# A change to a kernel

A Trainium2 kernel in Tile for eight cores. Each change is traced through the code before it is run; then its result is given, and at the end why.

## The inputs

From the reference program:

~~~python
D_MODEL = 2048
BATCH = 1
SEQ = 512
DEPTH = 1
D_MIX = D_MODEL
ATT_WIDTH = D_MIX // 2
ATT_HEADS = 16
ATT_HEAD_DIM = ATT_WIDTH // ATT_HEADS
DILATED_PATTERNS = ((128, 1), (512, 4), (2048, 16))
GLA_WIDTH = D_MIX - ATT_WIDTH
GLA_HEADS = 4
GLA_KEY_WIDTH = GLA_WIDTH // 2
GLA_DK = GLA_KEY_WIDTH // GLA_HEADS
GLA_DV = GLA_WIDTH // GLA_HEADS
GLA_GATE_RANK = 16
GLA_GATE_NORM = 16.0
GLA_CHUNK = 64
REL_BUCKETS = 32
REL_MAX_DIST = 1024
EPS = 1e-6
NEG_INF = -1e30
PROJ_SIZES = (ATT_WIDTH, ATT_WIDTH, ATT_WIDTH, ATT_WIDTH,
              GLA_KEY_WIDTH, GLA_KEY_WIDTH, GLA_WIDTH, GLA_WIDTH,
              GLA_GATE_RANK, GLA_GATE_RANK)
PROJ_COLS = int(sum(PROJ_SIZES))
PROJ_SPLITS = [int(s) for s in np.cumsum(PROJ_SIZES)[:-1]]
kernel_name = "hybrid_dilated_attn_gla_block"
_drawn_inputs = setup_float32
def setup_float32(seed: int = 0) -> dict:
    key = jax.random.key(0)
    ks = jax.random.split(key, 14)
    f32 = jnp.float32
    x = jax.random.normal(ks[0], (BATCH, SEQ, D_MODEL), f32)
    c = jax.random.normal(ks[1], (BATCH, D_MODEL), f32)
    w_cond = jax.random.normal(ks[2], (DEPTH, D_MODEL, 3 * D_MODEL), f32) * (0.5 * D_MODEL ** -0.5)
    b_cond = jax.random.normal(ks[3], (DEPTH, 3 * D_MODEL), f32) * 0.02
    w_in = jax.random.normal(ks[4], (DEPTH, D_MODEL, PROJ_COLS), f32) * (D_MODEL ** -0.5)
    gla_gate_up_fwd = jax.random.normal(ks[5], (DEPTH, GLA_GATE_RANK, GLA_KEY_WIDTH), f32) * (GLA_GATE_RANK ** -0.5)
    gla_gate_bias_fwd = jax.random.normal(ks[6], (DEPTH, GLA_KEY_WIDTH), f32) * 0.01
    gla_gate_up_bwd = jax.random.normal(ks[7], (DEPTH, GLA_GATE_RANK, GLA_KEY_WIDTH), f32) * (GLA_GATE_RANK ** -0.5)
    gla_gate_bias_bwd = jax.random.normal(ks[8], (DEPTH, GLA_KEY_WIDTH), f32) * 0.01
    gla_norm_gain = 1.0 + 0.02 * jax.random.normal(ks[9], (DEPTH, GLA_WIDTH), f32)
    rel_bias = jax.random.normal(ks[10], (REL_BUCKETS, ATT_HEADS), f32) * 0.5
    w_out = jax.random.normal(ks[11], (DEPTH, D_MIX, D_MODEL), f32) * (D_MIX ** -0.5)
    final_gain = 1.0 + 0.02 * jax.random.normal(ks[12], (D_MODEL,), f32)
    return {"x": x, "c": c, "w_cond": w_cond, "b_cond": b_cond, "w_in": w_in,
            "gla_gate_up_fwd": gla_gate_up_fwd, "gla_gate_bias_fwd": gla_gate_bias_fwd,
            "gla_gate_up_bwd": gla_gate_up_bwd, "gla_gate_bias_bwd": gla_gate_bias_bwd,
            "gla_norm_gain": gla_norm_gain, "rel_bias": rel_bias, "w_out": w_out,
            "final_gain": final_gain}
def setup_float32(seed=0):
    import zlib
    import numpy as np
    out = dict(_drawn_inputs(seed))
    spreads = {}
    factors = {'b_cond': 3.817,
     'gla_gate_up_fwd': 3.991,
     'gla_gate_bias_fwd': 49.709,
     'gla_gate_up_bwd': 3.325,
     'gla_gate_bias_bwd': 42.043,
     'gla_norm_gain': 29.018,
     'rel_bias': 5.499,
     'final_gain': 8.358}
    for name, (base, spread) in spreads.items():
        noise = np.random.default_rng([zlib.crc32(name.encode()), seed]).standard_normal(out[name].shape)
        drawn = base * np.exp(spread * noise) if base else spread * noise
        out[name] = __import__('jax').numpy.asarray(drawn.astype(out[name].dtype))
    for name, factor in factors.items():
        out[name] = (out[name] * factor).astype(out[name].dtype)
    return out
def setup_inputs():
    return {k: jnp.asarray(v).astype(jnp.bfloat16) for k, v in setup_float32(0).items()}
~~~

## The kernel

This version passes the check below.

~~~python
import numpy as np
import ml_dtypes
from concourse import mybir
import concourse.bass as bass
BF = mybir.dt.bfloat16
F32 = mybir.dt.float32
U16 = mybir.dt.uint16
ACT = mybir.ActivationFunctionType
ALU = mybir.AluOpType
GROUP = [list(range(8))]
EPS = 1e-6
def input_shard_spec():
    return {}
def _bucket(rel):
    n = np.abs(rel)
    large = 8 + (np.log(np.maximum(n, 1) / 8) / np.log(1024 / 8) * 8).astype(np.int32)
    large = np.minimum(large, 15)
    return np.where(rel > 0, 16, 0) + np.where(n < 8, n, large)
def _constants():
    delta = np.arange(1024) - 511
    bucket = _bucket(delta)
    onehot = np.zeros((32, 1024), np.float32)
    onehot[bucket, np.arange(1024)] = 1.0
    count = (np.abs(delta) <= 64).astype(np.int32)
    count += (delta % 4 == 0) & (np.abs(delta) <= 256)
    count += delta % 16 == 0
    logc = np.where(count > 0, np.log(np.maximum(count, 1)), -1e30).astype(np.float32)
    j = np.arange(128)[:, None]
    i = np.arange(128)[None, :]
    bf = ml_dtypes.bfloat16
    tri = np.stack([np.eye(128), np.eye(128)[::-1], j <= i, j >= i, (j - i) % 64 == 0], axis=1).astype(bf)
    return onehot.astype(bf), np.stack([logc, logc]), tri
def kernel(tc, ins, outs):
    nc = tc.nc
    onehot_d, logc_d, tri_d = [nc.inline_tensor(a, name=n) for a, n in zip(_constants(), ("onehot", "logc", "tri"))]
    fdram = nc.dram_tensor("fdram", [2, 2, 1024], BF)
    x = ins["x"][0]
    wc = ins["w_cond"][0].rearrange("(p j) n -> p j n", j=16)
    wi = ins["w_in"][0].rearrange("(k p) n -> p k n", p=128)
    wo_d = ins["w_out"][0].rearrange("(k p) n -> p k n", p=128)
    out = outs[0][0]
    pid = nc.sync.partition_id()
    pidg = nc.gpsimd.partition_id()
    pidv = nc.vector.partition_id()
    nc.scalar.preload_act_table_set("natural_log_exp_and_others")
    def after(a, b, kind=mybir.DependencyClass.Sync):
        tc.add_manual_dep(a.ins, b.ins.name, mybir.DependencyInfo(kind, mybir.DependencyReason.DATA), reason="pace")
    def order(a, b):
        after(a, b, mybir.DependencyClass.NoSync)
    with tc.sbuf_pool(name="sb", bufs=1) as sb, tc.psum_pool(name="ps", bufs=2) as ps:
        def T(shape, dt, name, bufs=1, tag=None):
            return sb.tile(shape, dt, name=name, bufs=bufs, tag=tag or name)
        def acc(shape, name):
            return ps.tile(shape, F32, name=name, tag="acc", bufs=4)
        def sps(shape, name):
            return ps.tile(shape, F32, name=name, tag="s", bufs=2)
        def trp(shape, name):
            return ps.tile(shape, BF, name=name, tag="tr", bufs=2)
        fl = T([2, 2, 1024], F32, "fl", tag="hT")
        xab = [T([128, 8, 4, 2, 64], BF, f"xab{i}", tag=f"xab{i}") for i in range(2)]
        mod = T([128, 8, 4], F32, "mod")
        ssg = T([128, 8, 4], F32, "ssg")
        aall = [T([128, 8, 128], BF, f"aall{b}") for b in range(4)]
        zall = [T([128, 8, 258], U16, f"zall{b}") for b in range(4)]
        x1 = T([128, 1024], BF, "x1")
        for h in range(2):
            nc.sync.dma_start(out=x1[h * 64:(h + 1) * 64, :], in_=x[bass.ds(pid * 64, 64), h * 1024:(h + 1) * 1024])
        tri = T([128, 5, 128], BF, "tri")
        nc.scalar.dma_start(out=tri[:], in_=tri_d[:, :, :])
        ident, flip = tri[:, 0, :], tri[:, 1, :]
        cT = T([128, 16], BF, "cT")
        nc.scalar.dma_start(out=cT[:], in_=ins["c"][0].rearrange("(p j) -> p j", j=16))
        wcs = T([128, 16, 512], BF, "wcs", tag="big")
        for h in range(4):
            js = slice(4 * h, 4 * h + 4)
            for lo, off in ((256, 0), (0, 2048)):
                nc.sync.dma_start(out=wcs[:, js, lo:lo + 256], in_=wc[:, js, bass.ds(pid * 256 + off, 256)])
        brow = T([1, 2, 256], BF, "brow")
        nc.gpsimd.dma_start(out=brow[:], in_=ins["b_cond"][0:1].rearrange("o (t n) -> o t n", t=3)[:, 0:2, bass.ds(pidg * 256, 256)])
        rel = T([32, 2], BF, "rel")
        nc.gpsimd.dma_start(out=rel[:], in_=ins["rel_bias"][:, bass.ds(pidg * 2, 2)])
        onehot = T([32, 1024], BF, "onehot")
        nc.gpsimd.dma_start(out=onehot[:], in_=onehot_d[:, :])
        logc = fl[:, 1]
        nc.gpsimd.dma_start(out=logc, in_=logc_d[:, :])
        up = T([33, 2, 128], BF, "up")
        nc.vector.memset(up[:], 0.0)
        ones = T([1, 1], BF, "ones")
        nc.vector.memset(ones[:], 1.0)
        zero4 = T([128, 4], BF, "zero4")
        nc.vector.memset(zero4[:], 0.0)
        epst = T([128, 1], F32, "epst")
        nc.vector.memset(epst[:], EPS)
        lns = T([128, 1], F32, "lns")
        nc.vector.memset(lns[:], float(np.log(128.0 ** -0.5)))
        nhalf = T([128, 4], F32, "nhalf")
        nc.vector.memset(nhalf[:], -0.5)
        lrT = T([33, 512], BF, "lrT")
        nc.vector.memset(lrT[32:33, :], 1.0)
        pair = T([128, 128], F32, "pair")
        nc.vector.tensor_copy(pair[:], tri[:, 4, :])
        ce = T([128, 16], F32, "ce")
        nc.scalar.activation(ce[:], cT[:], ACT.Exp, scale=-1.0)
        nc.vector.tensor_scalar_add(ce[:], ce[:], 1.0)
        nc.vector.reciprocal(ce[:], ce[:])
        sc = T([128, 16], BF, "sc")
        nc.vector.tensor_mul(sc[:], ce[:], cT[:])
        sq = T([128, 1024], BF, "sq")
        ssx = T([128, 1], F32, "ssx")
        rx = T([128, 1], F32, "rx")
        nc.scalar.activation(sq[:], x1[:], ACT.Square, accum_out=ssx[:])
        pss = sps([128, 1], "pss")
        nc.tensor.matmul(pss[:], pair[:], ssx[:], start=True, stop=True)
        nc.scalar.activation(rx[:], pss[:], ACT.Ln, bias=epst[:], scale=1.0 / 2048)
        nc.scalar.activation(rx[:], rx[:], ACT.Exp, scale=-0.5)
        xn = T([128, 1024], BF, "xn")
        nc.vector.tensor_scalar(xn[:], x1[:], rx[:], None, ALU.mult)
        xT1 = [T([128, 4, 128], BF, f"xT1{i}") for i in range(2)]
        for i in range(2):
            tp = trp([128, 4, 128], "tp")
            for j in range(4):
                itp = nc.tensor.transpose(tp[:, j, :], xn[:, (4 * i + j) * 128:(4 * i + j + 1) * 128], ident)
            if i == 0:
                nc.vector.tensor_copy(xT1[i][:], tp[:])
            else:
                nc.scalar.copy(xT1[i][:], tp[:])
        gqk = T([128, 8, 512], BF, "gqk")
        gall = T([128, 8, 512], BF, "gall")
        shared = [t[:] for t in (*xab, mod, gqk, ssg, gall, *aall, *zall)]
        with tc.collective(replica_groups=GROUP, shared_outs=shared, sems=14) as cc:
            sems = iter(cc.sems)
            def send(dst, srct):
                sem = next(sems)
                n = cc.remote_dma_broadcast_einops(dst, srct, remote_sem=sem, repeat="R p f -> S p R f")
                return lambda: cc.wait_inc(sem, n, acquire=[dst])
            rx0 = send(xab[0][:].rearrange("p r a b c -> p r (a b c)"), xT1[0][:].rearrange("p a b -> p (a b)"))
            pm = sps([128, 4], "pm")
            order(nc.tensor.matmul(pm[:], ident, zero4[:], start=True, stop=False, skip_group_check=True), itp)
            bro = [brow[:, 1, 0:128], brow[:, 1, 128:256], brow[:, 0, 0:128], brow[:, 0, 128:256]]
            for n in range(4):
                nc.tensor.matmul(pm[:, n:n + 1], bro[n], ones[:], start=False, stop=False, skip_group_check=True)
            for j in range(16):
                for n in range(4):
                    ipm = nc.tensor.matmul(pm[:, n:n + 1], wcs[:, j, n * 128:(n + 1) * 128], sc[:, j:j + 1],
                                     start=False, stop=(j == 15 and n == 3), skip_group_check=True)
            mod1 = T([128, 4], F32, "mod1")
            nc.vector.tensor_scalar_add(mod1[:, 0:2], pm[:, 0:2], 1.0)
            modi = nc.vector.tensor_copy(mod1[:, 2:4], pm[:, 2:4])
            rmod = send(mod[:], mod1[:])
            rx1 = send(xab[1][:].rearrange("p r a b c -> p r (a b c)"), xT1[1][:].rearrange("p a b -> p (a b)"))
            hcol = (pidg // 2) * 128
            nc.gpsimd.dma_start(out=up[0:16, 0, :], in_=ins["gla_gate_up_fwd"][0, :, bass.ds(hcol, 128)])
            nc.gpsimd.dma_start(out=up[16:32, 1, :], in_=ins["gla_gate_up_bwd"][0, :, bass.ds(hcol, 128)])
            nc.gpsimd.dma_start(out=up[32:33, 0, :], in_=ins["gla_gate_bias_fwd"][0:1, bass.ds(hcol, 128)])
            nc.gpsimd.dma_start(out=up[32:33, 1, :], in_=ins["gla_gate_bias_bwd"][0:1, bass.ds(hcol, 128)])
            rx0()
            rmod()
            rx1()
            def wload(name, off, gate=None):
                w = T([128, 16, 128], BF, name, tag="w", bufs=3)
                i = nc.sync.dma_start(out=w[:], in_=wi[:, :, bass.ds(off, 128)])
                if gate is not None:
                    after(i, gate)
                return w
            wT1 = T([128, 16, 160], BF, "wT1")
            for lo in (0, 4):
                for base in (lo, lo + 8):
                    ks = slice(base, base + 4)
                    i = nc.sync.dma_start(out=wT1[:, ks, 0:128], in_=wi[:, ks, bass.ds(pid * 128 + 5120, 128)])
                    after(i, modi)
                if lo == 0:
                    after(nc.sync.dma_start(out=wT1[:, :, 128:160], in_=wi[:, :, 7168:7200]), modi)
            wg1 = wload("wg1", (pid % 2) * 512 + (pid // 2) * 128 + 4096)
            waq = wload("waq", pid * 128)
            wak = wload("wak", pid * 128 + 1024)
            w2 = T([128, 2, 16, 128], BF, "w2", tag="xab1")
            wgg, wav = w2[:, 0], w2[:, 1]
            fsb = fl[:, 0]
            fh = T([2, 1024], BF, "fh", tag="D", bufs=2)
            flo = T([2, 1024], BF, "flo", tag="D", bufs=2)
            for hf in range(2):
                cols = slice(hf * 512, (hf + 1) * 512)
                pf = sps([2, 512], "pf")
                order(nc.tensor.matmul(pf[:], rel[:], onehot[:, cols], start=True, stop=True), ipm)
                order(nc.vector.tensor_add(fsb[:, cols], pf[:], logc[:, cols]), modi)
            nc.vector.tensor_copy(fh[:], fsb)
            nc.vector.tensor_tensor(flo[:], fsb, fh[:], ALU.subtract)
            nc.gpsimd.dma_start(out=fdram[:, 0, :], in_=fh[:])
            nc.gpsimd.dma_start(out=fdram[:, 1, :], in_=flo[:])
            KORDER = [k + 8 * h for k in range(8) for h in range(2)]
            hT = T([128, 16, 512], BF, "hT")
            for n, kt in enumerate(KORDER):
                src_ = xab[(kt % 8) // 4][:, :, kt % 4, kt // 8, :]
                dst = hT[:, kt, :].rearrange("p (r t) -> p r t", r=8)
                s1, s2 = mod[:, kt // 2, kt % 2:kt % 2 + 1], mod[:, kt // 2, 2 + kt % 2:3 + kt % 2]
                if n % 3 == 2:
                    nc.scalar.activation(dst, src_, ACT.Identity, bias=s2, scale=s1)
                else:
                    nc.vector.tensor_scalar(dst, src_, s1, s2, ALU.mult, ALU.add)
            wt = T([128, 512], BF, "wt")
            nc.vector.memset(wt[:], 0.0)
            wf = sps([128, 512], "wf")
            for n in range(10):
                order(nc.tensor.matmul(wf[:], wt[:, 0:128], wt[:], start=(n == 0), stop=(n == 9)), ipm)
            pT1 = [acc([128, 160], "pT1") for _ in range(4)]
            for n, kt in enumerate(KORDER):
                for b in range(4):
                    nc.tensor.matmul(pT1[b][:], hT[:, kt, b * 128:(b + 1) * 128], wT1[:, kt, :], start=(n == 0), stop=(n == 15))
            gv = T([128, 4, 128], BF, "gv")
            lr = T([128, 4, 32], BF, "lr")
            for b in range(4):
                nc.vector.tensor_copy(lr[:, b, :], pT1[b][:, 128:160])
                nc.scalar.copy(gv[:, b, :], pT1[b][:, 0:128])
            def colproj(w, p):
                for n, kt in enumerate(KORDER):
                    nc.tensor.matmul(p[:], w[:, kt, :], hT[:, kt, :], start=(n == 0), stop=(n == 15))
                return p
            pl = trp([32, 512], "pl")
            for b in range(4):
                nc.tensor.transpose(pl[:, b * 128:(b + 1) * 128], lr[:, b, :], ident)
            nc.vector.tensor_copy(lrT[0:32, :], pl[:])
            pzs = []
            for d in range(2):
                pz = acc([128, 512], "pz")
                nc.tensor.matmul(pz[:], up[:, d, :], lrT[:], start=True, stop=True)
                u = T([128, 512], F32, "u", bufs=2)
                nc.vector.tensor_scalar(u[:], pz[:], -1.0, 40.0, ALU.mult, ALU.min)
                nc.scalar.activation(u[:], u[:], ACT.Exp)
                nc.scalar.activation(u[:], u[:], ACT.Ln, bias=1.0)
                pzs.append((pz, u))
            fac = {}
            for d in range(2):
                pz, u = pzs[d]
                g = T([128, 512], F32, "g", bufs=2)
                nc.vector.scalar_tensor_tensor(g[:], pz[:], -1.0, u[:], ALU.mult, ALU.max)
                cs = T([128, 513], F32, f"cs{d}")
                nc.vector.memset(cs[:, 0:1], 0.0)
                nc.vector.tensor_tensor_scan(cs[:, 1:513], g[:], g[:], 0.0, ALU.add, ALU.bypass)
                C = cs[:, 1:513] if d == 0 else cs[:, 0:512]
                m = T([128, 4], F32, f"m{d}")
                nc.vector.tensor_copy(m[:], cs[:, 64:512:128])
                D = T([128, 4, 128], F32, "D", bufs=2)
                nc.vector.tensor_tensor(D[:], C.rearrange("p (c i) -> p c i", c=4), m[:].unsqueeze(2).to_broadcast([128, 4, 128]), ALU.subtract)
                sq_ = -1.0 / 16 if d == 0 else 1.0 / 16
                fq = T([128, 512], BF, f"fq{d}")
                fk = T([128, 512], BF, f"fk{d}")
                nc.scalar.activation(fk[:], D[:].rearrange("p c i -> p (c i)"), ACT.Exp, scale=-sq_)
                nc.scalar.activation(fq[:], D[:].rearrange("p c i -> p (c i)"), ACT.Exp, scale=sq_, bias=lns[:])
                dm = T([128, 3], F32, f"dm{d}")
                nc.vector.tensor_tensor(dm[:], m[:, 1:4], m[:, 0:3], ALU.subtract)
                f = T([128, 3], F32, f"f{d}")
                nc.scalar.activation(f[:], dm[:], ACT.Exp, scale=-1.0 / 16)
                fac[d] = (fq, fk, f)
            nc.sync.dma_start(out=wgg, in_=wi[:, :, bass.ds(pid * 128 + 6144, 128)])
            pg = colproj(wg1, sps([128, 512], "pg"))
            gqk1 = T([128, 512], BF, "gqk1")
            nc.scalar.copy(gqk1[:], pg[:])
            rgqk = send(gqk[:], gqk1[:])
            rgqk()
            Rall = T([128, 2, 2, 896], BF, "R", tag="xab0")
            nc.gpsimd.dma_start(out=Rall[:], in_=bass.AP(fdram, 0, [[1, 128], [1024, 4], [1, 896]]))
            pq = colproj(waq, acc([128, 512], "pq"))
            aq = T([128, 512], BF, "aq")
            iaq = nc.scalar.activation(aq[:], pq[:], ACT.Copy, scale=0.125)
            after(nc.sync.dma_start(out=wav, in_=wi[:, :, bass.ds(pid * 128 + 2048, 128)]), iaq)
            pk = colproj(wak, acc([128, 512], "pk"))
            ak = T([128, 512], BF, "ak")
            iak = nc.scalar.copy(ak[:], pk[:])
            wg = T([128, 16, 256], BF, "wg")
            after(nc.sync.dma_start(out=wg[:], in_=wc[:, :, bass.ds(pid * 256 + 4096, 256)]), iak)
            wo = T([128, 16, 256], BF, "wo")
            after(nc.sync.dma_start(out=wo[:], in_=wo_d[:, :, bass.ds(pid * 256, 256)]), iak)
            wag = wload("wag", pid * 128 + 3072, iak)
            bg = T([128, 256], BF, "bg")
            after(nc.sync.dma_start(out=bg[:], in_=ins["b_cond"][0:1, bass.ds(pid * 256 + 4096, 256)].to_broadcast([128, 256])), iak)
            gn = T([128, 128], BF, "gn")
            after(nc.sync.dma_start(out=gn[:], in_=ins["gla_norm_gain"][0:1, bass.ds(pid * 128, 128)].to_broadcast([128, 128])), iak)
            fg = T([128, 256], BF, "fg")
            after(nc.sync.dma_start(out=fg[:], in_=ins["final_gain"][bass.ds(pid * 256, 256)].unsqueeze(0).to_broadcast([128, 256])), iak)
            xs = T([128, 4, 256], BF, "xs")
            after(nc.sync.dma_start(out=xs[:], in_=x.rearrange("(b p) d -> p b d", p=128)[:, :, bass.ds(pid * 256, 256)]), iak)
            big2 = T([128, 8192], BF, "big2", tag="big")
            PTall = big2[:, 0:4096].rearrange("p (u k t) -> p u k t", u=8, k=4)
            Mall = big2[:, 4096:4096 + 3584].bitcast(F32).rearrange("p (h j) -> p h j", h=2)
            M = []
            for h in range(2):
                t = Mall[:, h]
                for hf in range(2):
                    cols = slice(hf * 448, (hf + 1) * 448)
                    pM = sps([128, 448], "pM")
                    nc.tensor.matmul(pM[:], flip, Rall[:, h, 0, cols], start=True, stop=False)
                    nc.tensor.matmul(pM[:], flip, Rall[:, h, 1, cols], start=False, stop=True)
                    nc.scalar.copy(t[:, cols], pM[:])
                M.append(t)
            PTs, rds = {}, {}
            def scores(b, h):
                hp = slice(h * 64, h * 64 + 64)
                s = sps([128, 512], "s")
                nc.tensor.matmul(s[:], aq[hp, b * 128:(b + 1) * 128], ak[hp, :], start=True, stop=True)
                sbt = T([128, 512], F32, "sbt", bufs=2)
                nm = T([128, 1], F32, "nm", bufs=4)
                i = nc.vector.tensor_tensor_reduce(sbt[:], s[:], M[h][:, 384 - 128 * b:896 - 128 * b], -1.0, 3e38, ALU.add, ALU.min, accum_out=nm[:])
                order(i, iqt[1])
                P = T([128, 512], BF, "P", bufs=2)
                den = T([128, 1], F32, "den", bufs=8)
                nc.scalar.activation(P[:], sbt[:], ACT.Exp, bias=nm[:], scale=-1.0, accum_out=den[:])
                ptp = trp([128, 512], "ptp")
                for k in range(4):
                    nc.tensor.transpose(ptp[:, k * 128:(k + 1) * 128], P[:, k * 128:(k + 1) * 128], ident)
                PT = PTall[:, 2 * b + h]
                if h == 0:
                    nc.vector.tensor_copy(PT.rearrange("p a b -> p (a b)"), ptp[:])
                else:
                    nc.scalar.copy(PT.rearrange("p a b -> p (a b)"), ptp[:])
                rd = T([128, 1], F32, "rd", bufs=8)
                nc.vector.reciprocal(rd[:], den[:])
                PTs[b, h], rds[b, h] = PT, rd
            p2 = pidv // 2 * 2
            o_ps = acc([128, 4, 128], "o_ps")
            qts, atts, Ss = {}, {}, {}
            iqt = []
            def gla_dir(d):
                fq, fk, f = fac[d]
                qt = T([128, 512], BF, f"qt{d}")
                kt_ = T([128, 512], BF, f"kt{d}")
                nc.vector.tensor_mul(kt_[:], gqk[:, bass.ds(p2 + 1, 1), :].rearrange("p a f -> p (a f)"), fk[:])
                iqt.append(nc.vector.tensor_mul(qt[:], gqk[:, bass.ds(p2, 1), :].rearrange("p a f -> p (a f)"), fq[:]))
                seq = [0, 1, 2] if d == 0 else [3, 2, 1]
                pt = trp([128, 4, 128], "pt")
                for c in seq:
                    nc.tensor.transpose(pt[:, c, :], kt_[:, c * 128:(c + 1) * 128], ident)
                kk = T([128, 4, 128], BF, f"kk{d}")
                lo = min(seq)
                nc.scalar.copy(kk[:, lo:lo + 3, :], pt[:, lo:lo + 3, :])
                pa = acc([128, 4, 128], "pa")
                for c in range(4):
                    cc_ = slice(c * 128, (c + 1) * 128)
                    nc.tensor.matmul(pa[:, c, :], kt_[:, cc_], qt[:, cc_], start=True, stop=True)
                att = T([128, 4, 128], BF, f"att{d}")
                nc.vector.scalar_tensor_tensor(att[:], pa[:], 3e38, tri[:, 2 + d:3 + d, :].to_broadcast([128, 4, 128]), ALU.min, ALU.mult)
                pkv = acc([128, 4, 128], "pkv")
                for c in seq:
                    nc.tensor.matmul(pkv[:, c, :], kk[:, c, :], gv[:, c, :], start=True, stop=True)
                S = T([128, 4, 128], BF, f"S{d}")
                U = None
                for n, c in enumerate(seq):
                    fi = c if d == 0 else c - 1
                    Un = T([128, 128], F32, "U", bufs=4)
                    if U is None:
                        nc.vector.tensor_copy(Un[:], pkv[:, c, :])
                    else:
                        fp = seq[n - 1] if d == 0 else seq[n - 1] - 1
                        nc.vector.scalar_tensor_tensor(Un[:], U[:], f[:, fp:fp + 1], pkv[:, c, :], ALU.mult, ALU.add)
                    U = Un
                    tgt = c + 1 if d == 0 else c - 1
                    nc.vector.tensor_scalar(S[:, tgt, :], U[:], f[:, fi:fi + 1], None, ALU.mult)
                qts[d], atts[d], Ss[d] = qt, att, S
            av = T([128, 4, 128], BF, "av")
            sag = T([128, 4, 128], F32, "sag")
            sgg = T([128, 4, 128], F32, "sgg")
            gb = T([128, 4, 128], F32, "gb")
            def tokproj(w, b):
                p = acc([128, 128], "pT2")
                for n, kt in enumerate(KORDER):
                    nc.tensor.matmul(p[:], hT[:, kt, b * 128:(b + 1) * 128], w[:, kt, :], start=(n == 0), stop=(n == 15))
                return p
            def gated(p, dst, b):
                th = T([128, 128], F32, "th", bufs=2)
                nc.scalar.activation(th[:], p[:], ACT.Tanh, scale=0.5)
                nc.vector.scalar_tensor_tensor(dst[:, b, :], th[:], 1.0, p[:], ALU.add, ALU.mult)
            gla_dir(0)
            gla_dir(1)
            for b in range(4):
                gated(tokproj(wgg, b), sgg, b)
                nc.vector.tensor_tensor(gb[:, b, :], sgg[:, b, :], gn[:], ALU.mult)
                if b < 2:
                    scores(0, b)
            for c in range(4):
                ops = [(atts[0][:, c, :], gv[:, c, :]), (atts[1][:, c, :], gv[:, c, :])]
                if c > 0:
                    ops.append((qts[0][:, c * 128:(c + 1) * 128], Ss[0][:, c, :]))
                if c < 3:
                    ops.append((qts[1][:, c * 128:(c + 1) * 128], Ss[1][:, c, :]))
                for n, (l, r) in enumerate(ops):
                    nc.tensor.matmul(o_ps[:, c, :], l, r, start=(n == 0), stop=(n == len(ops) - 1))
            ssg1 = T([128, 4], F32, "ssg1")
            for c in range(4):
                junk = T([128, 128], BF, "junk", bufs=2)
                nc.scalar.activation(junk[:], o_ps[:, c, :], ACT.Square, accum_out=ssg1[:, c:c + 1])
            send(ssg[:], ssg1[:])()
            og = T([128, 4, 128], F32, "og")
            nc.vector.tensor_tensor(og[:], o_ps[:], gb[:], ALU.mult)
            for b in range(4):
                p = tokproj(wav, b)
                nc.scalar.activation(av[:, b, :], p[:], ACT.Copy, scale=0.5)
                if b < 2:
                    scores(1, b)
            crep = T([128, 16, 128], BF, "crep")
            nc.gpsimd.tensor_copy(crep[:], sc[:].unsqueeze(2).to_broadcast([128, 16, 128]))
            pgate = acc([128, 256], "pgate")
            for j in range(16):
                nc.tensor.matmul(pgate[:], crep[:, j, :], wg[:, j, :], start=(j == 0), stop=(j == 15))
            gate = T([128, 256], F32, "gate")
            nc.vector.tensor_add(gate[:], pgate[:], bg[:])
            def fold(eng, kts):
                for kt in kts:
                    eng.tensor_tensor(wo[:, kt, :], wo[:, kt, :], gate[:], ALU.mult)
            vg = T([128, 4], F32, "vg")
            ivg = nc.vector.tensor_tensor(vg[:], ssg[:, bass.ds(p2, 1), :].rearrange("p a f -> p (a f)"),
                                    ssg[:, bass.ds(p2 + 1, 1), :].rearrange("p a f -> p (a f)"), ALU.add)
            nc.vector.tensor_scalar(vg[:], vg[:], 4.0 / 256, 4.0 * EPS, ALU.mult, ALU.add)
            rg = T([128, 4], F32, "rg")
            nc.gpsimd.tensor_tensor(rg[:], vg[:], nhalf[:], ALU.pow)
            gf = T([128, 4, 128], BF, "gf")
            for c in range(4):
                nc.vector.tensor_scalar(gf[:, c, :], og[:, c, :], rg[:, c:c + 1], None, ALU.mult)
            ptg = trp([128, 512], "ptg")
            for c in range(4):
                nc.tensor.transpose(ptg[:, c * 128:(c + 1) * 128], gf[:, c, :], ident)
            gT = T([128, 512], BF, "gT")
            nc.vector.tensor_copy(gT[:], ptg[:])
            send(gall[:], gT[:])()
            last = cc.last_trigger
            fold(nc.gpsimd, range(8, 16))
            fold(nc.vector, range(0, 8))
            def attn(b):
                gated(tokproj(wag, b), sag, b)
                a = T([128, 128], BF, "a", bufs=2)
                for h in range(2):
                    hp = slice(h * 64, h * 64 + 64)
                    oa = sps([128, 64], "oa")
                    for k in range(4):
                        nc.tensor.matmul(oa[:], PTs[b, h][:, k, :], av[:, k, hp], start=(k == 0), stop=(k == 3))
                    nc.vector.scalar_tensor_tensor(a[:, hp], oa[:], rds[b, h][:], sag[:, b, hp], ALU.mult, ALU.mult)
                pta = trp([128, 128], "pta")
                nc.tensor.transpose(pta[:], a[:], ident)
                aT = T([128, 128], BF, "aT", bufs=2)
                nc.scalar.copy(aT[:], pta[:])
                send(aall[b][:], aT[:])()
            def proj_out(b):
                p = acc([128, 256], "py")
                nc.tensor.matmul(p[:], ident, xs[:, b, :], start=True, stop=False)
                for kt in range(8):
                    nc.tensor.matmul(p[:], gall[:, kt, b * 128:(b + 1) * 128], wo[:, 8 + kt, :], start=False, stop=False)
                for kt in range(8):
                    nc.tensor.matmul(p[:], aall[b][:, kt, :], wo[:, kt, :], start=False, stop=(kt == 7))
                z = T([128, 258], U16, "z", bufs=4)
                nc.vector.tensor_tensor(z[:, 0:256].bitcast(BF), p[:], fg[:], ALU.mult)
                junk2 = T([128, 256], BF, "junk2", bufs=2)
                nc.scalar.activation(junk2[:], p[:], ACT.Square, accum_out=z[:, 256:258].bitcast(F32))
                send(zall[b][:], z[:])()
            for b in range(4):
                attn(b)
                if b < 2:
                    scores(b + 2, 0)
                    scores(b + 2, 1)
                if b > 0:
                    proj_out(b - 1)
            proj_out(3)
            for b in range(4):
                st = T([128, 1], F32, "st", bufs=4)
                nc.vector.tensor_reduce(st[:], zall[b][:, :, 256:258].bitcast(F32), axis=mybir.AxisListType.XY, op=ALU.add)
                nc.scalar.activation(st[:], st[:], ACT.Sqrt, bias=epst[:], scale=1.0 / 2048)
                rr = T([128, 1], F32, "rr", bufs=4)
                nc.vector.reciprocal(rr[:], st[:])
                ot = T([128, 8, 256], BF, "ot", tag="w", bufs=3)[:]
                nc.vector.tensor_scalar(ot, zall[b][:, :, 0:256].bitcast(BF), rr[:], None, ALU.mult)
                nc.sync.dma_start(out=out[b * 128:(b + 1) * 128, :], in_=ot.rearrange("p a f -> p (a f)"))
~~~

## The check

Each version is built for the chip and then run in the instruction-level simulator with its race detector on. The run must end, and the outputs must be finite and agree with the reference within bounds. A version can fail by a data race, a semaphore race, a deadlock, NaN or inf, wrong values, a read of memory that it has not written, or a refusal by the build. The simulator fills memory that was never written with NaN and refuses most reads of bytes that still belong to an earlier tile. Tile gives a tile its slot at its first write; tiles of one tag take their slots in the order in which the code first writes them, while other ready work may be reordered; a deadlock over slots is found when the kernel is built. The race detector takes semaphore waits and drains, with what follows from them, as order. Queue order serves between TensorE's matmuls and transposes, except in the row-tile case below; on another engine it does not order a compute instruction's write after an earlier compute instruction's read, whatever the distance. It also counts as data races, when nothing orders them, two engines on one PSUM bank and 32-partition quadrant, reads included; two matmuls from different row tiles of one tiling mode into one bank and quadrant; and two Pool instructions in which different Q7 cores both read or both write the same 16 partitions, the cores being counted from each operand's start partition. A wait on an engine's compute instruction covers its earlier compute instructions. Most reads of SBUF or PSUM bytes last written under another tensor's name are refused, padding included.

## Change 1, to the kernel above

~~~diff
--- before.py
+++ after.py
@@ -143,6 +143,8 @@
                 for n in range(4):
                     ipm = nc.tensor.matmul(pm[:, n:n + 1], wcs[:, j, n * 128:(n + 1) * 128], sc[:, j:j + 1],
                                      start=False, stop=(j == 15 and n == 3), skip_group_check=True)
+                if j == 11:
+                    ipm11 = ipm
             mod1 = T([128, 4], F32, "mod1")
             nc.vector.tensor_scalar_add(mod1[:, 0:2], pm[:, 0:2], 1.0)
             modi = nc.vector.tensor_copy(mod1[:, 2:4], pm[:, 2:4])
@@ -167,26 +169,14 @@
                 for base in (lo, lo + 8):
                     ks = slice(base, base + 4)
                     i = nc.sync.dma_start(out=wT1[:, ks, 0:128], in_=wi[:, ks, bass.ds(pid * 128 + 5120, 128)])
-                    after(i, modi)
+                    after(i, ipm11 if lo == 0 else modi)
                 if lo == 0:
-                    after(nc.sync.dma_start(out=wT1[:, :, 128:160], in_=wi[:, :, 7168:7200]), modi)
+                    after(nc.sync.dma_start(out=wT1[:, :, 128:160], in_=wi[:, :, 7168:7200]), ipm11)
             wg1 = wload("wg1", (pid % 2) * 512 + (pid // 2) * 128 + 4096)
             waq = wload("waq", pid * 128)
             wak = wload("wak", pid * 128 + 1024)
             w2 = T([128, 2, 16, 128], BF, "w2", tag="xab1")
             wgg, wav = w2[:, 0], w2[:, 1]
-            fsb = fl[:, 0]
-            fh = T([2, 1024], BF, "fh", tag="D", bufs=2)
-            flo = T([2, 1024], BF, "flo", tag="D", bufs=2)
-            for hf in range(2):
-                cols = slice(hf * 512, (hf + 1) * 512)
-                pf = sps([2, 512], "pf")
-                order(nc.tensor.matmul(pf[:], rel[:], onehot[:, cols], start=True, stop=True), ipm)
-                order(nc.vector.tensor_add(fsb[:, cols], pf[:], logc[:, cols]), modi)
-            nc.vector.tensor_copy(fh[:], fsb)
-            nc.vector.tensor_tensor(flo[:], fsb, fh[:], ALU.subtract)
-            nc.gpsimd.dma_start(out=fdram[:, 0, :], in_=fh[:])
-            nc.gpsimd.dma_start(out=fdram[:, 1, :], in_=flo[:])
             KORDER = [k + 8 * h for k in range(8) for h in range(2)]
             hT = T([128, 16, 512], BF, "hT")
             for n, kt in enumerate(KORDER):
@@ -196,7 +186,19 @@
                 if n % 3 == 2:
                     nc.scalar.activation(dst, src_, ACT.Identity, bias=s2, scale=s1)
                 else:
-                    nc.vector.tensor_scalar(dst, src_, s1, s2, ALU.mult, ALU.add)
+                    ihT = nc.vector.tensor_scalar(dst, src_, s1, s2, ALU.mult, ALU.add)
+            fsb = fl[:, 0]
+            fh = T([2, 1024], BF, "fh", tag="D", bufs=2)
+            flo = T([2, 1024], BF, "flo", tag="D", bufs=2)
+            for hf in range(2):
+                cols = slice(hf * 512, (hf + 1) * 512)
+                pf = sps([2, 512], "pf")
+                order(nc.tensor.matmul(pf[:], rel[:], onehot[:, cols], start=True, stop=True), ipm)
+                order(nc.vector.tensor_add(fsb[:, cols], pf[:], logc[:, cols]), ihT)
+            nc.vector.tensor_copy(fh[:], fsb)
+            nc.vector.tensor_tensor(flo[:], fsb, fh[:], ALU.subtract)
+            nc.gpsimd.dma_start(out=fdram[:, 0, :], in_=fh[:])
+            nc.gpsimd.dma_start(out=fdram[:, 1, :], in_=flo[:])
             wt = T([128, 512], BF, "wt")
             nc.vector.memset(wt[:], 0.0)
             wf = sps([128, 512], "wf")
@@ -205,15 +207,17 @@
             pT1 = [acc([128, 160], "pT1") for _ in range(4)]
             for n, kt in enumerate(KORDER):
                 for b in range(4):
-                    nc.tensor.matmul(pT1[b][:], hT[:, kt, b * 128:(b + 1) * 128], wT1[:, kt, :], start=(n == 0), stop=(n == 15))
+                    iT1 = nc.tensor.matmul(pT1[b][:], hT[:, kt, b * 128:(b + 1) * 128], wT1[:, kt, :], start=(n == 0), stop=(n == 15))
             gv = T([128, 4, 128], BF, "gv")
             lr = T([128, 4, 32], BF, "lr")
             for b in range(4):
                 nc.vector.tensor_copy(lr[:, b, :], pT1[b][:, 128:160])
                 nc.scalar.copy(gv[:, b, :], pT1[b][:, 0:128])
-            def colproj(w, p):
+            def colproj(w, p, prev=None):
                 for n, kt in enumerate(KORDER):
-                    nc.tensor.matmul(p[:], w[:, kt, :], hT[:, kt, :], start=(n == 0), stop=(n == 15))
+                    i = nc.tensor.matmul(p[:], w[:, kt, :], hT[:, kt, :], start=(n == 0), stop=(n == 15))
+                    if n == 0 and prev is not None:
+                        order(i, prev)
                 return p
             pl = trp([32, 512], "pl")
             for b in range(4):
@@ -224,15 +228,15 @@
                 pz = acc([128, 512], "pz")
                 nc.tensor.matmul(pz[:], up[:, d, :], lrT[:], start=True, stop=True)
                 u = T([128, 512], F32, "u", bufs=2)
-                nc.vector.tensor_scalar(u[:], pz[:], -1.0, 40.0, ALU.mult, ALU.min)
-                nc.scalar.activation(u[:], u[:], ACT.Exp)
+                nc.scalar.activation(u[:], pz[:], ACT.Abs)
+                nc.scalar.activation(u[:], u[:], ACT.Exp, scale=-1.0)
                 nc.scalar.activation(u[:], u[:], ACT.Ln, bias=1.0)
                 pzs.append((pz, u))
             fac = {}
             for d in range(2):
                 pz, u = pzs[d]
                 g = T([128, 512], F32, "g", bufs=2)
-                nc.vector.scalar_tensor_tensor(g[:], pz[:], -1.0, u[:], ALU.mult, ALU.max)
+                nc.vector.scalar_tensor_tensor(g[:], pz[:], 0.0, u[:], ALU.min, ALU.subtract)
                 cs = T([128, 513], F32, f"cs{d}")
                 nc.vector.memset(cs[:, 0:1], 0.0)
                 nc.vector.tensor_tensor_scan(cs[:, 1:513], g[:], g[:], 0.0, ALU.add, ALU.bypass)
@@ -241,7 +245,7 @@
                 nc.vector.tensor_copy(m[:], cs[:, 64:512:128])
                 D = T([128, 4, 128], F32, "D", bufs=2)
                 nc.vector.tensor_tensor(D[:], C.rearrange("p (c i) -> p c i", c=4), m[:].unsqueeze(2).to_broadcast([128, 4, 128]), ALU.subtract)
-                sq_ = -1.0 / 16 if d == 0 else 1.0 / 16
+                sq_ = 1.0 / 16 if d == 0 else -1.0 / 16
                 fq = T([128, 512], BF, f"fq{d}")
                 fk = T([128, 512], BF, f"fk{d}")
                 nc.scalar.activation(fk[:], D[:].rearrange("p c i -> p (c i)"), ACT.Exp, scale=-sq_)
@@ -249,10 +253,10 @@
                 dm = T([128, 3], F32, f"dm{d}")
                 nc.vector.tensor_tensor(dm[:], m[:, 1:4], m[:, 0:3], ALU.subtract)
                 f = T([128, 3], F32, f"f{d}")
-                nc.scalar.activation(f[:], dm[:], ACT.Exp, scale=-1.0 / 16)
+                nc.scalar.activation(f[:], dm[:], ACT.Exp, scale=1.0 / 16)
                 fac[d] = (fq, fk, f)
             nc.sync.dma_start(out=wgg, in_=wi[:, :, bass.ds(pid * 128 + 6144, 128)])
-            pg = colproj(wg1, sps([128, 512], "pg"))
+            pg = colproj(wg1, sps([128, 512], "pg"), iT1)
             gqk1 = T([128, 512], BF, "gqk1")
             nc.scalar.copy(gqk1[:], pg[:])
             rgqk = send(gqk[:], gqk1[:])
@@ -282,16 +286,6 @@
             big2 = T([128, 8192], BF, "big2", tag="big")
             PTall = big2[:, 0:4096].rearrange("p (u k t) -> p u k t", u=8, k=4)
             Mall = big2[:, 4096:4096 + 3584].bitcast(F32).rearrange("p (h j) -> p h j", h=2)
-            M = []
-            for h in range(2):
-                t = Mall[:, h]
-                for hf in range(2):
-                    cols = slice(hf * 448, (hf + 1) * 448)
-                    pM = sps([128, 448], "pM")
-                    nc.tensor.matmul(pM[:], flip, Rall[:, h, 0, cols], start=True, stop=False)
-                    nc.tensor.matmul(pM[:], flip, Rall[:, h, 1, cols], start=False, stop=True)
-                    nc.scalar.copy(t[:, cols], pM[:])
-                M.append(t)
             PTs, rds = {}, {}
             def scores(b, h):
                 hp = slice(h * 64, h * 64 + 64)
@@ -319,6 +313,7 @@
             o_ps = acc([128, 4, 128], "o_ps")
             qts, atts, Ss = {}, {}, {}
             iqt = []
+            st1 = {}
             def gla_dir(d):
                 fq, fk, f = fac[d]
                 qt = T([128, 512], BF, f"qt{d}")
@@ -335,8 +330,14 @@
                 pa = acc([128, 4, 128], "pa")
                 for c in range(4):
                     cc_ = slice(c * 128, (c + 1) * 128)
-                    nc.tensor.matmul(pa[:, c, :], kt_[:, cc_], qt[:, cc_], start=True, stop=True)
+                    ia = nc.tensor.matmul(pa[:, c, :], kt_[:, cc_], qt[:, cc_], start=True, stop=True)
                 att = T([128, 4, 128], BF, f"att{d}")
+                st1[d] = (pa, att, kk, seq)
+                qts[d], atts[d] = qt, att
+                return ia
+            def gla_states(d):
+                pa, att, kk, seq = st1[d]
+                f = fac[d][2]
                 nc.vector.scalar_tensor_tensor(att[:], pa[:], 3e38, tri[:, 2 + d:3 + d, :].to_broadcast([128, 4, 128]), ALU.min, ALU.mult)
                 pkv = acc([128, 4, 128], "pkv")
                 for c in seq:
@@ -354,7 +355,7 @@
                     U = Un
                     tgt = c + 1 if d == 0 else c - 1
                     nc.vector.tensor_scalar(S[:, tgt, :], U[:], f[:, fi:fi + 1], None, ALU.mult)
-                qts[d], atts[d], Ss[d] = qt, att, S
+                Ss[d] = S
             av = T([128, 4, 128], BF, "av")
             sag = T([128, 4, 128], F32, "sag")
             sgg = T([128, 4, 128], F32, "sgg")
@@ -369,7 +370,19 @@
                 nc.scalar.activation(th[:], p[:], ACT.Tanh, scale=0.5)
                 nc.vector.scalar_tensor_tensor(dst[:, b, :], th[:], 1.0, p[:], ALU.add, ALU.mult)
             gla_dir(0)
-            gla_dir(1)
+            ipa = gla_dir(1)
+            M = []
+            for h in range(2):
+                t = Mall[:, h]
+                for hf in range(2):
+                    cols = slice(hf * 448, (hf + 1) * 448)
+                    pM = sps([128, 448], "pM")
+                    order(nc.tensor.matmul(pM[:], flip, Rall[:, h, 0, cols], start=True, stop=False), ipa)
+                    nc.tensor.matmul(pM[:], flip, Rall[:, h, 1, cols], start=False, stop=True)
+                    nc.scalar.copy(t[:, cols], pM[:])
+                M.append(t)
+            gla_states(0)
+            gla_states(1)
             for b in range(4):
                 gated(tokproj(wgg, b), sgg, b)
                 nc.vector.tensor_tensor(gb[:, b, :], sgg[:, b, :], gn[:], ALU.mult)
@@ -401,10 +414,9 @@
             for j in range(16):
                 nc.tensor.matmul(pgate[:], crep[:, j, :], wg[:, j, :], start=(j == 0), stop=(j == 15))
             gate = T([128, 256], F32, "gate")
-            nc.vector.tensor_add(gate[:], pgate[:], bg[:])
+            igate = nc.vector.tensor_add(gate[:], pgate[:], bg[:])
             def fold(eng, kts):
-                for kt in kts:
-                    eng.tensor_tensor(wo[:, kt, :], wo[:, kt, :], gate[:], ALU.mult)
+                return [eng.tensor_tensor(wo[:, kt, :], wo[:, kt, :], gate[:], ALU.mult) for kt in kts]
             vg = T([128, 4], F32, "vg")
             ivg = nc.vector.tensor_tensor(vg[:], ssg[:, bass.ds(p2, 1), :].rearrange("p a f -> p (a f)"),
                                     ssg[:, bass.ds(p2 + 1, 1), :].rearrange("p a f -> p (a f)"), ALU.add)
@@ -413,16 +425,18 @@
             nc.gpsimd.tensor_tensor(rg[:], vg[:], nhalf[:], ALU.pow)
             gf = T([128, 4, 128], BF, "gf")
             for c in range(4):
-                nc.vector.tensor_scalar(gf[:, c, :], og[:, c, :], rg[:, c:c + 1], None, ALU.mult)
+                igf = nc.vector.tensor_scalar(gf[:, c, :], og[:, c, :], rg[:, c:c + 1], None, ALU.mult)
             ptg = trp([128, 512], "ptg")
             for c in range(4):
                 nc.tensor.transpose(ptg[:, c * 128:(c + 1) * 128], gf[:, c, :], ident)
             gT = T([128, 512], BF, "gT")
             nc.vector.tensor_copy(gT[:], ptg[:])
             send(gall[:], gT[:])()
-            last = cc.last_trigger
-            fold(nc.gpsimd, range(8, 16))
-            fold(nc.vector, range(0, 8))
+            order(igate, ivg)
+            for i in fold(nc.gpsimd, range(8, 16)):
+                order(i, cc.last_trigger)
+            for i in fold(nc.vector, range(0, 8)):
+                order(i, igf)
             def attn(b):
                 gated(tokproj(wag, b), sag, b)
                 a = T([128, 128], BF, "a", bufs=2)
@@ -433,13 +447,14 @@
                         nc.tensor.matmul(oa[:], PTs[b, h][:, k, :], av[:, k, hp], start=(k == 0), stop=(k == 3))
                     nc.vector.scalar_tensor_tensor(a[:, hp], oa[:], rds[b, h][:], sag[:, b, hp], ALU.mult, ALU.mult)
                 pta = trp([128, 128], "pta")
-                nc.tensor.transpose(pta[:], a[:], ident)
+                ipta = nc.tensor.transpose(pta[:], a[:], ident)
                 aT = T([128, 128], BF, "aT", bufs=2)
-                nc.scalar.copy(aT[:], pta[:])
+                iaT = nc.scalar.copy(aT[:], pta[:])
                 send(aall[b][:], aT[:])()
+                return ipta, iaT
             def proj_out(b):
                 p = acc([128, 256], "py")
-                nc.tensor.matmul(p[:], ident, xs[:, b, :], start=True, stop=False)
+                order(nc.tensor.matmul(p[:], ident, xs[:, b, :], start=True, stop=False), ipta)
                 for kt in range(8):
                     nc.tensor.matmul(p[:], gall[:, kt, b * 128:(b + 1) * 128], wo[:, 8 + kt, :], start=False, stop=False)
                 for kt in range(8):
@@ -447,16 +462,15 @@
                 z = T([128, 258], U16, "z", bufs=4)
                 nc.vector.tensor_tensor(z[:, 0:256].bitcast(BF), p[:], fg[:], ALU.mult)
                 junk2 = T([128, 256], BF, "junk2", bufs=2)
-                nc.scalar.activation(junk2[:], p[:], ACT.Square, accum_out=z[:, 256:258].bitcast(F32))
+                order(nc.scalar.activation(junk2[:], p[:], ACT.Square, accum_out=z[:, 256:258].bitcast(F32)), iaT)
                 send(zall[b][:], z[:])()
             for b in range(4):
-                attn(b)
+                ipta, iaT = attn(b)
                 if b < 2:
                     scores(b + 2, 0)
                     scores(b + 2, 1)
-                if b > 0:
-                    proj_out(b - 1)
-            proj_out(3)
+            for b in range(4):
+                proj_out(b)
             for b in range(4):
                 st = T([128, 1], F32, "st", bufs=4)
                 nc.vector.tensor_reduce(st[:], zall[b][:, :, 256:258].bitcast(F32), axis=mybir.AxisListType.XY, op=ALU.add)
~~~

### Trace

1. Hunks in order.
 - `ipm11` saves the j=11, n=3 matmul into `pm`.
 - The `wT1` loads with `lo == 0` are gated on `ipm11`; those with `lo == 4` stay on `modi`.
 - The `fsb`/`fh`/`flo`/`fdram` block moves from before to after the `hT` loop. Its `tensor_add` is now ordered behind `ihT`. It touches `fl` (tag "hT"), tag "D", and two "s" banks.
 - `iT1` saves the last `pT1` matmul, and `colproj` gains `prev`.
 - The gate maths is rewritten with `ACT.Abs`, and the signs of `g`, `sq_` and the scale of `f` flip.
 - The `pM`/`M` block moves after `gla_dir(1)`, ordered behind `ipa`; `gla_dir` is split into `gla_dir` and `gla_states`.
 - `igate` and the folds get NoSync orders, the vector folds behind `igf`.
 - `attn` returns `ipta, iaT`; all `proj_out` calls come after all `attn` calls.

2. `wT1` loads. Does an earlier load overwrite live bytes? `wT1 = T([128, 16, 160], BF, "wT1")` has its own tag, so no earlier tile lives in the slot. `ipm11` is a matmul inside the loop that traces before the loads, so the name exists. For lo=0 the bases are 0 and 8; for lo=4 they are 4 and 12; the four cover kt 0..15, and columns 128:160 come once. Closed by the private tag.

3. The moved `fsb` block, buffers first. `fl = T([2, 2, 1024], F32, "fl", tag="hT")` with the default `bufs=1`, so tag "hT" has one slot. `hT = T([128, 16, 512], BF, "hT")` takes tag "hT" too, also `bufs=1`. Sizes per partition: `fl` 2·1024·4 = 8192 bytes, `hT` 16·512·2 = 16384 bytes. There is one slot of 16384 bytes and two tiles for it.
 First write of `fl`: `nc.gpsimd.dma_start(out=logc, in_=logc_d[:, :])` with `logc = fl[:, 1]`, early in the code. First write of `hT`: n=0, kt=0 in the `KORDER` loop, on the vector engine. The order within the tag is therefore `fl`, then `hT`.

4. Question: when can `fl` be given up so that `hT` gets its slot? The release of a tile depends on all its accessors. Accessors of `fl`: the `logc` DMA; the two `tensor_add(fsb[:, cols], pf[:], logc[:, cols])`, which read `fl[:, 1]` and write `fl[:, 0]`; `tensor_copy(fh[:], fsb)`; and `tensor_tensor(flo[:], fsb, fh[:], ...)`.
 In the old order these were written before the `hT` loop and ordered behind `modi` only, so all of them could finish, `fl` was released, and `hT` kt=0 could be written. In the new order they come after the loop.

5. The new edge. `ihT = nc.vector.tensor_scalar(dst, src_, ...)` is set on every n with n % 3 != 2: n=0 (kt=0), n=1 (kt=8), not n=2, middle n=7 (kt=11), last n=15 (kt=15, 15 % 3 = 0). So `ihT` ends as the n=15 write into `hT[:, 15, :]`. Then `order(nc.vector.tensor_add(...), ihT)` makes both adds follow that write.

6. Following the chain. The n=15 write needs `hT` to hold its slot. `hT` can have the single slot only after `fl` is released. `fl` is released only after both adds, the copy and the subtract. Both adds must follow the n=15 write. Each requirement needs the next and the last needs the first: a closed cycle.
 Is there an escape by scheduling? Reordering ready work cannot help, since neither the adds nor any `hT` write is ready. Could `hT` take the slot first? No: `fl` is written first in code order, and a release before its later accessors would drop `logc`. Does NoSync soften the edge? It is still an ordering edge in the schedule, and both ends sit on the vector engine. Could there be a second slot? `bufs=1` for both, and `T` passes it on. The cycle stands, and a slot deadlock is found at build.

7. The rest of the block. `fh` and `flo` take the two "D" slots before `D` for d=0 and d=1, which wait for the `fdram` DMAs; the tag order is unchanged. The "s" order becomes pss, pm, pf, pf, wf, pg as before. `fdram` is written before `Rall` reads it in the code. Nothing else there fails.

8. Gate maths. Old: g = max(−z, ln(1+exp(min(−z, 40)))) = softplus(−z). New: u = ln(1+exp(−|z|)), g = min(z, 0) − u = −softplus(−z). The cumulative sums, `m`, `D` and `dm` all change sign. For d=0, `fq` had scale −1/16 and now has +1/16; `fk` uses −`sq_`; `f` goes from −1/16 to +1/16. Values agree. The Trainium skill's ScalarE page lists abs among the cheap functions present in every table set, and reading `pz` from PSUM into an SBUF `u` is legal for ScalarE. No fault.

9. `colproj(..., iT1)`: the order puts the first `pg` matmul behind the last `pT1` matmul, both TensorE, with no dependence backwards. Closed.

10. `pM` and the GLA split. "acc" first writes after the split: pa(0), pa(1), pkv(0), pkv(1), then pT2. With four slots, pkv(0) needs an older slot (such as that of pz, pq or pk), whose readers do not wait on it. Each `pa` is read by `att` in `gla_states`, before the first pT2. `o_ps` is first written after the wgg projections, so its slot comes then. `iqt[1]` exists before any `scores`, and `M` is filled before the first `scores(0, 0)`. "U" has 4 buffers for chains that read only the previous tile. No cycle.

11. Folds and gate. `igate` behind `ivg` waits for the `ssg` exchange; `ivg` does not read `gate`. `fold` on vector follows `igf`, which needs only `og` and `rg`. The Pool folds follow `cc.last_trigger`, whose engine and object are not printed; this cannot be settled, and it comes after step 6. `wo` is read in `proj_out`, later in the code.

12. Tail. `ipta` in `proj_out` is the outer variable, b=3 after the loop, so four `py` groups follow the last `pta`. "z" has 4 buffers for 4 trips, and `aall[b]` and `zall[b]` are separate per b. `attn` needs nothing from `proj_out`. Closed.

13. Weighing. Step 6 is certain on every schedule: `fl` and `hT` share the only slot of tag "hT", and the moved adds both keep `fl` alive and must follow the last vector write of `hT`. The other hunks show no fault in the printed lines. The forecast is a deadlock over the slot, found when the kernel is built, before any value is computed.

Verdict before the run: it deadlocks (chance of passing: 3 in 100).

### Result

The version deadlocked.

~~~text
concourse.bass_interp.DeadlockException: Deadlock detected!
Tile wf_321 (needed by I-322, InstMatmult from kernel.py::206) is waiting for a slot of tag 's' of pool 'ps' (bufs=2); all of that tag's slots are held by pf_309, pf_312.
Tile hT_290 (needed by I-293, InstActivation from kernel.py::187) is waiting for a slot of tag 'hT' (without tag= or offset=, a tile's tag is its name) of pool 'sb' (bufs=1); all of that tag's slots are held by fl_107.
Tile w2_289 (needed by I-462, InstDMACopy from kernel.py::258) is waiting for a slot of tag 'xab1' of pool 'sb' (bufs=1); all of that tag's slots are held by xab1_109.
If the tiles on a line above must be live at the same time, raise bufs= for their tag or give some of them another tag.
Core 0, ins I-311, InstTensorTensor from kernel.py::197 deadlocked waiting for instruction I-306, InstTensorScalarPtr from kernel.py::189 to start in instruction I-311
Core 0, ins I-314, InstTensorTensor from kernel.py::197 deadlocked waiting for instruction I-306, InstTensorScalarPtr from kernel.py::189 to start in instruction I-314
Core 0, ins I-315, InstTensorCopy from kernel.py::198 deadlocked waiting for instruction I-311, InstTensorTensor from kernel.py::197 to complete in instruction I-315
Core 0, ins I-315, InstTensorCopy from kernel.py::198 deadlocked waiting for instruction I-314, InstTensorTensor from kernel.py::197 to complete in instruction I-315
Core 0, ins I-316, InstTensorTensor from kernel.py::199 deadlocked waiting for instruction I-311, InstTensorTensor from kernel.py::197 to complete in instruction I-316
Core 0, ins I-316, InstTensorTensor from kernel.py::199 deadlocked waiting for instruction I-315, InstTensorCopy from kernel.py::198 to complete in instruction I-316
Core 0, ins I-316, InstTensorTensor from kernel.py::199 deadlocked waiting for instruction I-314, InstTensorTensor from kernel.py::197 to complete in instruction I-316
[cut]
~~~

## Trying a fix

Step 6 found this: `hT_290` waits for the slot held by `fl_107`, while adds I-311 and I-314 wait for I-306, an `hT` write. The waits of `wf_321` and `w2_289` follow from it. `fl` needs a slot outside tag "hT", whose next tile comes later. The message is cut.

~~~diff
--- before.py
+++ after.py
@@ -57,5 +57,5 @@
         def trp(shape, name):
             return ps.tile(shape, BF, name=name, tag="tr", bufs=2)
-        fl = T([2, 2, 1024], F32, "fl", tag="hT")
+        fl = T([2, 2, 1024], F32, "fl", tag="wg")
         xab = [T([128, 8, 4, 2, 64], BF, f"xab{i}", tag=f"xab{i}") for i in range(2)]
         mod = T([128, 8, 4], F32, "mod")
~~~

`fl` and `wg` both take 8192 bytes per partition, so the total stays unchanged; a separate slot might not fit. `hT` no longer waits for `fl`. The `wg` load waits for the adds, copy and subtract, none of which needs `wg`, and it fills its whole tile. The pf, wf, D and xab1 waits then resolve. The remaining risk is a second fault in the moved GLA, fold or tail code, which the deadlock hid; a pass is likelier. Chance of passing: 84 in 100.

The patched version passed the check.

The run confirms that moving `fl` off tag "hT" cures the fault for the check; the patched version was not run on a chip. The moved block and the edge to `ihT` stay. Given up is the independence of the `wg` load, which now also waits for `fl`'s last readers, and loads behind it on the sync queue may wait too. No other place needs mending. No hunk was tested alone.

## Why change 1 failed

One tag with `bufs=1` gives its second tile a slot only after the last accessor of its first. An accessor of the first tile must therefore not be ordered behind a write of the second. The slot count is in the code and in the message; the release rule is Tile's. Before the change the only order edge that the code gave the adds was the one to `modi`, and neither `modi` nor the `pf` matmuls that the adds read need a byte of `hT`, so the shared tag was harmless.

On a chip. The build stops while the instructions are being ordered, so no program exists and nothing reaches a chip.

The trace in hindsight. Steps 3 to 6 decided it, and they hold. The byte counts in step 3 and the choice of n=15 as the last vector write in step 5 recount. Step 11 left open what `cc.last_trigger` is; the patched version keeps that edge and passes, so for this check the doubt is closed. The trace named no second fault, and the run of the patched version showed none.

To carry over. When an instruction is given an order edge behind a write of a tile, check whether that tile can get its slot only once an earlier tile that the instruction accesses is released. With one slot for the tag, sharing the tag is enough; with more slots, count the tiles that are still held.
